# A change to a kernel

A Trainium2 kernel in Tile for eight cores. Each change is traced through the code before it is run; then its result is given, and at the end why.

## The inputs

From the reference program:

~~~python
D_MODEL = 2048
BATCH = 1
SEQ = 256
DEPTH = 1
CHUNK = 64
Q_BLOCK = 128
ROPE_THETA = 10000.0
NORM_EPS = 1e-6
N_HEADS = 16
N_KV_HEADS = 4
HEAD_DIM = 128
ATTN_WIDTH = N_HEADS * HEAD_DIM
KV_WIDTH = N_KV_HEADS * HEAD_DIM
TOPK_MAX = 256
N_IDX_HEADS = 16
IDX_DIM = 64
SSM_EXPAND = 2
SSM_WIDTH = SSM_EXPAND * D_MODEL
SSM_HEAD_DIM = 64
SSM_HEADS = SSM_WIDTH // SSM_HEAD_DIM
SSM_GROUPS = 8
SSM_STATE = 128
CONV_WIDTH = 4
CONV_CH = SSM_WIDTH + 2 * SSM_GROUPS * SSM_STATE
D_FF = -(-8 * D_MODEL // (3 * 256)) * 256
IN_SIZES = (ATTN_WIDTH, KV_WIDTH, KV_WIDTH, N_IDX_HEADS * IDX_DIM, IDX_DIM, N_IDX_HEADS, SSM_WIDTH, CONV_CH, SSM_HEADS)
IN_COLS = sum(IN_SIZES)
kernel_name = 'hybrid_dsa_ssd_block'
_drawn_inputs = setup_float32
def setup_float32(seed: int = 0) -> dict:
    key = jax.random.key(0)
    ks = jax.random.split(key, 20)
    f32 = jnp.float32
    L = DEPTH
    def nrm(k, shape, fan_in):
        return jax.random.normal(k, shape, f32) * (fan_in ** -0.5)
    def gain(k, shape):
        return 1.0 + 0.02 * jax.random.normal(k, shape, f32)
    dt0 = jnp.exp(jax.random.uniform(ks[8], (L, SSM_HEADS), f32, minval=math.log(1e-3), maxval=math.log(1e-1)))
    return {
        'x': jax.random.normal(ks[0], (BATCH, SEQ, D_MODEL), f32),
        'w_in': nrm(ks[1], (L, D_MODEL, IN_COLS), D_MODEL),
        'w_gate': nrm(ks[2], (L, D_MODEL, 2 * D_MODEL), D_MODEL),
        'w_attn_branch': nrm(ks[3], (L, ATTN_WIDTH, D_MODEL), ATTN_WIDTH),
        'w_ssm_branch': nrm(ks[4], (L, SSM_WIDTH, D_MODEL), SSM_WIDTH),
        'w_out': nrm(ks[5], (L, D_MODEL, D_MODEL), D_MODEL),
        'conv_w': nrm(ks[6], (L, CONV_WIDTH, CONV_CH), CONV_WIDTH),
        'conv_b': 0.02 * jax.random.normal(ks[7], (L, CONV_CH), f32),
        'dt_bias': dt0 + jnp.log(-jnp.expm1(-dt0)),
        'a_log': jnp.log(jax.random.uniform(ks[9], (L, SSM_HEADS), f32, minval=1.0, maxval=16.0)),
        'd_skip': 1.0 + 0.1 * jax.random.normal(ks[10], (L, SSM_HEADS), f32),
        'g_ssm_norm': gain(ks[11], (L, SSM_WIDTH)),
        'g_mix': gain(ks[12], (L, D_MODEL)),
        'g_ffn': gain(ks[13], (L, D_MODEL)),
        'w_ffn_in': nrm(ks[14], (L, D_MODEL, 2 * D_FF), D_MODEL),
        'w_ffn_out': nrm(ks[15], (L, D_FF, D_MODEL), D_FF),
        'g_final': gain(ks[16], (D_MODEL,)),
    }
def setup_float32(seed=0):
    import zlib
    import numpy as np
    out = dict(_drawn_inputs(seed))
    spreads = {}
    factors = {'conv_b': 3.793, 'g_ssm_norm': 5.338, 'g_ffn': 4.174, 'g_final': 2.904}
    for name, (base, spread) in spreads.items():
        noise = np.random.default_rng([zlib.crc32(name.encode()), seed]).standard_normal(out[name].shape)
        drawn = base * np.exp(spread * noise) if base else spread * noise
        out[name] = __import__('jax').numpy.asarray(drawn.astype(out[name].dtype))
    for name, factor in factors.items():
        out[name] = (out[name] * factor).astype(out[name].dtype)
    return out
def setup_inputs():
    return {k: jnp.asarray(v).astype(jnp.bfloat16) for k, v in setup_float32(0).items()}
~~~

## The kernel

This version passes the check below. Parts that the changes do not touch are left out, as marked.

~~~python
import numpy as np
from contextlib import ExitStack
from concourse import mybir
import concourse.bass as bass
ACT = mybir.ActivationFunctionType
ALU = mybir.AluOpType
AX = mybir.AxisListType
BF = mybir.dt.bfloat16
F32 = mybir.dt.float32
SH = ("core_a", "core_b", "hbm")
GROUP = [list(range(8))]
EPS = 1e-6
NEG = -1e30
SENT = -3e38
O_K, O_V, O_QI, O_KI, O_Z, O_X, O_DT = 2048, 2560, 3072, 4096, 4176, 8272, 14416
def input_shard_spec():
    return {
        "w_attn_branch": (None, None, SH),
        "w_ssm_branch": (None, SH, None),
        "w_out": (None, None, SH),
        "w_ffn_out": (None, SH, None),
        "dt_bias": (None, SH),
        "a_log": (None, SH),
        "d_skip": (None, SH),
        "g_ssm_norm": (None, SH),
        "g_ffn": (None, SH),
    }
def _bf16(a):
    import ml_dtypes
    return np.ascontiguousarray(a).astype(ml_dtypes.bfloat16)
def _rope_table(dim):
    t = np.arange(256, dtype=np.float32)
    inv = (10000.0 ** (-np.arange(0, dim, 2, dtype=np.float32) / dim)).astype(np.float32)
    ang = t[:, None] * inv[None, :]
    cs = np.stack([np.cos(ang), np.sin(ang)], 1).astype(np.float32)
    return np.ascontiguousarray(cs.reshape(2, 128, 2, dim // 2).transpose(1, 0, 2, 3)).reshape(128, -1)
def kernel(tc, ins, outs):
# ... lines 38 to 40 left out
    W = {k: v[0] for k, v in ins.items() if len(v.shape) == 3}
    x = W["x"]
    V, S, G, T = nc.vector, nc.scalar, nc.gpsimd, nc.tensor
# ... lines 44 to 69 left out
    with ExitStack() as es:
        P = es.enter_context(tc.sbuf_pool(name="sb", bufs=1))
        PS = es.enter_context(tc.psum_pool(name="ps", bufs=1))
        alias = {"hn": "zs", "h20": "rl0", "h21": "rl1", "dg": "rl0", "mt10": "it1", "mt11": "wk", "mt2": "it2", "red0": "rb", "red1": "qr", "hhi": "irot", "hlo": "iT", "h2s": "qb", "yt0": "rkv", "yt1": "visb", "lmt": "kvall", "hres": "isc", "hT": "isum"}
        def sb(name, shape, dt=BF, tag=None, bufs=1):
            return P.tile(shape, dt, name=name, tag=tag or alias.get(name, name), bufs=bufs)
        def mm():
            return PS.tile([128, 512], F32, name="mm", tag="mm", bufs=4)
        def aux(dt=F32):
            return PS.tile([128, 512 if dt == F32 else 1024], dt, name="aux", tag="aux", bufs=4)
        def send(dst, src, **kw):
            send2([(dst, src)], **kw)
        turn = [0]
        def send2(pairs, **kw):
            dsts = [d for d, _ in pairs]
            stream = ("even", "odd")[turn[0] % 2]
            turn[0] += 1
            with tc.collective(replica_groups=GROUP, shared_outs=dsts, sems=len(pairs), stream=stream) as cc:
                incs = [cc.remote_dma_broadcast_einops(d, src, remote_sem=cc.sems[i], **kw)
                        for i, (d, src) in enumerate(pairs)]
                for i, d in enumerate(dsts):
                    cc.wait_inc(cc.sems[i], incs[i], acquire=[d])
        es.enter_context(tc.manual_schedule())
        SYNC = mybir.DependencyInfo(mybir.DependencyClass.Sync, mybir.DependencyReason.DATA)
# ... lines 94 to 97 left out
        def xload(j, q):
            (nc.sync, nc.scalar)[j].dma_start(out=xnt[:, j, q * 512:(q + 1) * 512],
                                              in_=x[j * 128:(j + 1) * 128, q * 512:(q + 1) * 512])
# ... lines 101 to 117 left out
        gate, skip = [None], [0]
        def wdma(dst, src):
            d = nc.sync.dma_start(out=dst, in_=src)
            if gate[0] is not None and skip[0] > 0:
                skip[0] -= 1
            elif gate[0] is not None:
                tc.add_manual_dep(d.ins, gate[0].ins.name, SYNC, reason="exchange first")
                gate[0] = None
            if len(hist) >= 4:
                tc.add_manual_dep(d.ins, hist[-4].ins.name, SYNC, reason="bounded prefetch")
            hist.append(d)
        NS = 10
        count = [0]
        def slot():
            n = count[0]
            count[0] += 1
            return P.tile([128, 4224], BF, name=f"ws{n}", tag=f"W{n % NS}")
        def load(nk, nc_, parts):
            t = slot()[:, 0:nk * nc_].rearrange("p (k c) -> p k c", k=nk)
            for k0, k1, c0, c1, src in parts:
                wdma(t[:, k0:k1, c0:c1], src)
            return t
        def sl_(r, c, n, h=4, d0=0):
            st = 16 // h
            return [(k, k + st, d0, d0 + n, r[:, k:k + st, bass.ds(c, n)]) for k in range(0, 16, st)]
        def full(r):
            return [(k, k + 4, 0, 256, r[:, k:k + 4, :]) for k in range(0, 16, 4)]
        wq = slot()[:, 0:4096].rearrange("p (k c) -> p k c", k=16)
        for q in range(4):
# ... lines 147 to 193 left out
        V.memset(xr[:, :, 0:3], 0.0)
        wps = mm()
        for _ in range(8):
            T.matmul(wps[:], warm[:, 0:128], warm[:], start=True, stop=True)
        vp = aux(BF)
        T.transpose(vp[0:128, 0:16], gmx[:], ident[0:16, 0:16])
        vt0 = sb("vt0", [128, 16], F32)
        V.tensor_copy(vt0[:], vp[:, 0:16])
        xT = sb("xT", [128, 16, 256], tag="XT")
        ssq4 = sb("ssq4", [128, 2, 2], F32)
        junkt = sb("junkt", [128, 4, 1024], tag="YS")
        def xtr(q):
            for hf in range(2):
                tp = aux(BF)
                for j in range(2):
                    for kk in range(2):
# ... lines 210 to 218 left out
        def xsq(j, hf, eng):
            src = xnt[:, j, hf * 1024:(hf + 1) * 1024]
            if eng is S:
                S.activation(junkt[:, 2 * j + hf, :], src, ACT.Square, accum_out=ssq4[:, hf, j:j + 1])
            else:
                V.scalar_tensor_tensor(junkt[:, 2 * j + hf, :], src, 1.0, src, ALU.mult, ALU.mult,
                                       accum_out=ssq4[:, hf, j:j + 1])
        def tokmm(w, c0, c1, ks, dst, kmajor=True):
            jk = [(j, k) for k in ks for j in range(2)] if kmajor else [(j, k) for j in range(2) for k in ks]
            for j, k in jk:
                T.matmul(dst(j), xT[:, k, j * 128:(j + 1) * 128], w[:, k, c0:c1], start=(k == 0), stop=(k == 15))
        def chmm(wt, ps, xx):
            fs = []
            for b in range(2):
                for k in range(16):
                    fs.append(lambda b=b, k=k: T.matmul(
                        ps[:, b * 256:(b + 1) * 256], wt[:, k, b * 128:(b + 1) * 128], xx[:, k, :],
                        start=(k == 0), stop=(k == 15)))
            return fs
        def run(fs, n=99):
            for _ in range(min(n, len(fs))):
                fs.pop(0)()
        pA = [mm() for _ in range(2)]
        def qmm(q):
            tokmm(wq, 0, 256, range(4 * q, 4 * q + 4), lambda j: pA[j][:, 0:256])
        xtr(0)
        xtr(1)
# ... lines 246 to 261 left out
        for j in range(2):
            V.tensor_scalar(dg[:, j, :], ident, rinv[:, j:j + 1], None, ALU.mult)
        px = mm()
        x01 = chmm(wx01, px, xT)
        run(x01, 14)
        vt = sb("vt", [128, 36], F32)
        vp2 = aux(BF)
        T.transpose(vp2[0:128, 0:36], vecs[0:36, :], ident[0:36, 0:36])
        rp = aux()
        for j in range(2):
            T.matmul(rp[:, j * 128:(j + 1) * 128], onesf[:], dg[:, j, :], start=True, stop=True)
        run(x01)
        rb = sb("rb", [128, 256], F32)
        V.tensor_copy(rb[:], rp[:, 0:256])
# ... lines 276 to 280 left out
        def cwt(w, b):
            c = 6 + 4 * w + b if b < 4 else 22 + 2 * w + (b - 4)
            return vt[:, c:c + 1]
        qb = sb("qb", [128, 2, 256])
        for j in range(2):
            S.activation(qb[:, j, :], pA[j][:, 0:256], ACT.Copy, scale=rinv[:, j:j + 1])
        xa = sb("xa", [128, 6, 256], tag="xa")
        def convA(b0, ps, raw=True):
            if not raw:
                S.activation(xr[:, b0:b0 + 2, 3:259], ps[:].rearrange("p (b t) -> p b t", b=2), ACT.Copy)
            else:
                V.tensor_tensor(xr[:, b0:b0 + 2, 3:259], ps[:].rearrange("p (b t) -> p b t", b=2),
                                rb[:].unsqueeze(1).broadcast_to([128, 2, 256]), ALU.mult)
            c0 = sb("c0", [128, 2, 256], F32, bufs=3)
            for b in range(2):
                S.activation(c0[:, b, :], xr[:, b0 + b, 3:259], ACT.Copy, scale=cwt(3, b0 + b))
            return c0
        def convBs(b0, c0, w):
            t = sb("cp", [128, 2, 256], F32, bufs=2)
            for b in range(2):
                S.activation(t[:, b, :], xr[:, b0 + b, w:w + 256], ACT.Copy, scale=cwt(w, b0 + b))
            G.tensor_tensor(c0[:], c0[:], t[:], ALU.add)
        def convB(b0, c0):
            for w in range(3):
                for b in range(2):
                    V.scalar_tensor_tensor(c0[:, b, :], xr[:, b0 + b, w:w + 256], cwt(w, b0 + b), c0[:, b, :],
                                           ALU.mult, ALU.add)
        def convC(b0, c0):
            for b in range(2):
                S.activation(xa[:, b0 + b, :], c0[:, b, :], ACT.Silu, bias=cbias[:, b0 + b:b0 + b + 1])
        xTn = sb("xTn", [128, 16, 256], tag="XN")
        def norm(ks, eng):
            for k in ks:
                eng.tensor_tensor(xTn[:, k, :], xT[:, k, :], rb[:], ALU.mult)
# ... lines 315 to 317 left out
        scr = sb("scr", [128, 3584], F32, tag="YS")
        def rope(dst, src, nh, tab):
            n = 2 * nh * 64 * 2
            t1 = scr[:, 0:n].rearrange("p (j g d) -> p j g d", j=2, d=64)
            t2 = scr[:, 768:768 + n].rearrange("p (j h two d) -> p j h two d", j=2, h=nh, two=2)
            G.tensor_tensor(t1, src.rearrange("p j (g d) -> p j g d", d=64),
                            tab[:, :, 0, :].unsqueeze(2).broadcast_to([128, 2, 2 * nh, 64]), ALU.mult)
            s5 = src.rearrange("p j (h two d) -> p j h two d", two=2, d=64)
            sbq = tab[:, :, 1, :].unsqueeze(2).broadcast_to([128, 2, nh, 64])
            G.tensor_tensor(t2[:, :, :, 0, :], s5[:, :, :, 1, :], sbq, ALU.mult)
            G.tensor_tensor(t2[:, :, :, 1, :], s5[:, :, :, 0, :], sbq, ALU.mult)
            t15 = t1.rearrange("p j (h two) d -> p j h two d", two=2)
            d5 = dst.rearrange("p j (h two d) -> p j h two d", two=2, d=64)
            G.tensor_tensor(d5[:, :, :, 0, :], t15[:, :, :, 0, :], t2[:, :, :, 0, :], ALU.subtract)
            G.tensor_tensor(d5[:, :, :, 1, :], t15[:, :, :, 1, :], t2[:, :, :, 1, :], ALU.add)
        qr = sb("qr", [128, 2, 256])
        norm(range(10, 16), G)
        pB = mm()
        tokmm(wi, 0, 128, range(16), lambda j: pB[:, j * 216:j * 216 + 128], False)
        tokmm(wi, 128, 216, range(16), lambda j: pB[:, j * 216 + 128:(j + 1) * 216], False)
        pB3 = pB[:, 0:432].rearrange("p (j c) -> p j c", j=2)
        it1 = sb("it1", [128, 2, 6, 32], F32)
# ... lines 340 to 369 left out
        S.activation(aneg[:], dtbf[:, 1, :], ACT.Exp)
        px2 = mm()
        x23 = chmm(wx23, px2, xT)
        run(x23, 16)
        it = aux(BF)
        iT = sb("iT", [128, 2, 256])
        for j in range(2):
            for b in range(2):
                T.transpose(it[:, b * 256 + j * 128: b * 256 + (j + 1) * 128], irot[:, j, b * 128:(b + 1) * 128], ident)
        V.tensor_copy(iT[:], it[:, 0:512].rearrange("p (b t) -> p b t", b=2))
        run(x23, 5)
        isc = sb("isc", [128, 2, 256], F32)
        for j in range(2):
            rls = []
            for h in range(2):
                pd = aux()
                T.matmul(pd[:, 0:256], iT[64 * h:64 * h + 64, 0, j * 128:(j + 1) * 128],
                         iT[64 * h:64 * h + 64, 1, :], start=True, stop=True)
# ... lines 388 to 390 left out
            V.tensor_scalar(isc[:, j, :], rls[0][:], widx[:, j, 0:1], None, ALU.mult)
            gate[0] = V.scalar_tensor_tensor(isc[:, j, :], rls[1][:], widx[:, j, 1:2], isc[:, j, :], ALU.mult, ALU.add)
        run(x23)
        isum = sb("isum", [128, 2, 256], F32)
        send(isum[:], isc[:], rearrange="R (S a) j s -> S (a R) j s")
        rope(qr[:], qb[:], 2, ra)
        skip[0] = 2
# ... lines 398 to 418 left out
        c23 = convA(2, px2)
        pac = aux()
        def ac_matmuls():
            T.matmul(pac[:, 0:16], trif, aa[:].rearrange("p j h -> p (j h)"), start=True, stop=False)
            T.matmul(pac[:, 8:16], onesf[:], aa[:, 0, :], start=False, stop=True)
            T.matmul(pac[0:8, 128:256], aa[:, 0, :], trif, start=True, stop=True)
            T.matmul(pac[0:8, 256:384], aa[:, 0, :], onesf[:], start=True, stop=False)
            T.matmul(pac[0:8, 256:384], aa[:, 1, :], trif, start=False, stop=True)
        pkv = mm()
        for j in range(2):
            for k in range(16):
# ... lines 430 to 437 left out
        kvall = sb("kvall", [128, 8, 2, 128])
        send(kvall[:], kvs[:], repeat="R p j d -> S p R j d")
        nac = sb("nac", [128, 2, 8], F32)
        V.tensor_scalar(nac[:], pac[:, 0:16].rearrange("p (j h) -> p j h", j=2), -1.0, None, ALU.mult)
# ... lines 442 to 448 left out
        V.tensor_tensor(ac72[64:72, :], ac[:], lo1[:], ALU.subtract)
        Em = sb("Em", [128, 8, 384], tag="XNAT")
        def decay(h):
            pe = aux()
            T.matmul(pe[:, 0:256], selb[:, h, :], ac72[:], start=True, stop=False)
            T.matmul(pe[:, 0:128], ident, negm, start=False, stop=True)
            T.matmul(pe[:, 256:384], selb[:, h, :], ac72[:, 128:256], start=True, stop=False)
            T.matmul(pe[:, 256:384], ident, negm, start=False, stop=True)
            S.activation(Em[:, h, 0:256], pe[:, 0:256], ACT.Exp, bias=nac[:, 0, h:h + 1])
            S.activation(Em[:, h, 256:384], pe[:, 256:384], ACT.Exp, bias=nac[:, 1, h:h + 1])
        pz = mm()
        z01 = chmm(wz01, pz, xTn)
        run(z01, 12)
        pis = mm()
        for j in range(2):
            T.matmul(pis[0:32, 0:256], rsum[:, j, :], isum[:, j, :], start=(j == 0), stop=(j == 1))
        pbc = mm()
        bc = chmm(wbc, pbc, xTn)
        for h in range(8):
            decay(h)
            if h in (1, 3, 5):
                convBs(0, c01, h // 2)
            run(z01, 4)
            if not z01:
                run(bc, 4)
        run(bc)
        wf = []
        nf = [0]
        def ldf(n):
            for _ in range(n):
                p = nf[0]
                nf[0] += 1
                g, k0 = p // 4, 4 * (p % 4)
                if p % 3 == 0:
                    wf.append(slot()[:, 0:4224].rearrange("p (k c) -> p k c", c=352))
                o = (p % 3) * 4
                wdma(wf[-1][:, o:o + 4, :], wfr[:, k0:k0 + 4, bass.ds(pid * 704 + ((g % 2) * 5632 + (g // 2) * 352), 352)])
# ... lines 486 to 493 left out
        mask = sb("mask", [128, 2, 256])
        send(mask[:], mb[:], repeat="R (a j) s -> S (R a) j s", sizes={"a": 16})
        kv2 = sb("kv2", [128, 2, 2, 128])
        V.tensor_copy(kv2[:], kvall[:, bass.ds(kvh * 2, 2), :, :])
        gt = sb("gt", [128, 4, 256])
        yz = sb("yz", [128, 4, 256])
        ys = [sb(f"ys{t}", [128, 4, 128]) for t in range(2)]
        spa = sb("spa", [128, 4, 2048], tag="YS")
        def ssmPE(t):
            pv = aux()
            for b in range(4):
                for hh in range(2):
                    h = 2 * b + hh
                    o = pv[64 * hh:64 * hh + 64, b * 128:(b + 1) * 128]
                    T.matmul(o, xdt[:, 0, h, :], Em[:, h, t * 128:(t + 1) * 128], start=True, stop=(t == 0))
                    if t == 1:
                        T.matmul(o, xdt[:, 1, h, :], Em[:, h, 256:384], start=False, stop=True)
            return pv
        def ssmV(t, pv):
            yd = sb("yd", [128, 4, 128], bufs=2)
            tt = slice(t * 128, (t + 1) * 128)
            for b in range(4):
                V.scalar_tensor_tensor(yd[:, b, :], xa[:, b, tt], dsk[:, b:b + 1], pv[:, b * 128:(b + 1) * 128],
                                       ALU.mult, ALU.add)
            V.tensor_tensor(yz[:, :, tt], yd[:], zs[:, :, tt], ALU.mult)
            sq = sb("sq", [128, 4, 128], bufs=2)
            S.activation(sq[:], yz[:, :, tt], ACT.Square)
            return sq
        def ssmN(t, sq):
            pq_ = aux()
            for b in range(4):
                T.matmul(pq_[:, 0:128], onesb[:], sq[:, b, :], start=(b == 0), stop=(b == 3))
            rg = sb("rg", [128, 128], F32, bufs=2)
            S.activation(rg[:], pq_[:, 0:128], ACT.Ln, bias=epsb[:], scale=1.0 / 512)
            S.activation(rg[:], rg[:], ACT.Exp, scale=-0.5)
            return rg
        def ssmY(t, rg):
            for b in range(4):
                V.scalar_tensor_tensor(ys[t][:, b, :], yz[:, b, t * 128:(t + 1) * 128], gnrm[:, b:b + 1], rg[:],
                                       ALU.mult, ALU.mult)
        def ssmb(t):
            for n in range(4):
                po = mm()
                for k in range(4):
                    T.matmul(po[:], ys[t][:, k, :], wb[k // 2][:, k % 2, n * 512:(n + 1) * 512], start=(k == 0), stop=(k == 3))
                if n == 0 or n == 2 and t == 0:
                    V.tensor_copy(spa[:, t, n * 512:(n + 1) * 512], po[:])
                else:
                    gate[0] = S.activation(spa[:, t, n * 512:(n + 1) * 512], po[:], ACT.Copy)
        def sav(t):
            return spa[:, 2 + t, :].rearrange("p (r n) -> p r n", r=8)
        mT = [[sb(f"mT{t}{f}", [128, 128]) for f in range(2)] for t in range(2)]
        mt1 = [sb(f"mt1{t}", [128, 2, 128], F32) for t in range(2)]
        mt2 = sb("mt2", [128, 2, 128], F32)
        def fv(ap, o=0):
            return ap[:, o:o + 256].rearrange("p (f t) -> p f t", f=2)
        S.preload_act_table_set("silu_and_others")
        zs = sb("zs", [128, 4, 256], tag="zs")
        convB(2, c23)
        cbc = convA(4, pbc, False)
        convB(4, cbc)
        S.activation(zs[:, 0:2, :], pz[:].rearrange("p (b t) -> p b t", b=2), ACT.Silu)
        convC(0, c01)
        convC(2, c23)
        pz2 = mm()
        z23 = chmm(wz23, pz2, xTn)
        run(z23, 8)
        tq = aux(BF)
        qkT = sb("qkT", [128, 3, 256])
        for j in range(2):
# ... lines 564 to 566 left out
        S.activation(qkT[:], tq[:, 0:768].rearrange("p (h t) -> p h t", h=3), ACT.Copy)
        run(z23)
        lgs = []
        for j in range(2):
            lg = aux()
            n = 128 * (j + 1)
            for h in range(2):
# ... lines 574 to 578 left out
        S.preload_act_table_set("natural_log_exp_and_others")
        pg0 = mm()
        g0 = chmm(wg0, pg0, xTn)
        run(g0, 10)
        pg = aux()
        T.matmul(pg[:, 0:256], xa[:, 4, 0:128], xa[:, 5, :], start=True, stop=True)
        T.matmul(pg[:, 256:384], xa[:, 4, 128:256], xa[:, 5, 128:256], start=True, stop=True)
# ... lines 586 to 590 left out
        for j in range(2):
# ... lines 592 to 599 left out
            for h in range(2):
                S.activation(pr[:, h, 0:n], lm[:, h, 0:n], ACT.Exp, bias=nmx[:, h:h + 1], accum_out=sm[:, h:h + 1])
            prs.append((pr, sm))
        for h in range(8):
            (V if h < 6 else G).tensor_tensor(Em[:, h, :], Em[:, h, :], gm[:], ALU.mult)
        run(g0, 6)
        xdt = sb("xdt", [128, 2, 8, 64])
        for j in range(2):
            xp = aux(BF)
            for b in range(4):
                T.transpose(xp[:, b * 128:(b + 1) * 128], xa[:, b, j * 128:(j + 1) * 128], ident)
            V.tensor_tensor(xdt[:, j], xp[:, 0:512].rearrange("p (h c) -> p h c", h=8),
                            dt[:, j, :].unsqueeze(2).broadcast_to([128, 8, 64]), ALU.mult)
        for j in range(2):
# ... lines 614 to 617 left out
            for h in range(2):
                V.tensor_scalar(pr[:, h, 0:n], pr[:, h, 0:n], rs[:, h:h + 1], None, ALU.mult)
        pg1 = mm()
        def gate1(t):
            return [lambda b=b, k=k: T.matmul(
                pg1[:, t * 256 + b * 128:t * 256 + (b + 1) * 128], wg1[:, k, b * 128:(b + 1) * 128],
                xTn[:, k, t * 128:(t + 1) * 128], start=(k == 0), stop=(k == 15)) for b in range(2) for k in range(16)]
        run(gate1(0))
        run(g0, 8)
        pv0 = ssmPE(0)
        sq0 = ssmV(0, pv0)
        pv1 = ssmPE(1)
        ptp = aux(BF)
        for j in range(2):
            for h in range(2):
                for sblk in range(j + 1):
                    o = h * 384 + (j * 128 if sblk == 0 else 256)
                    T.transpose(ptp[:, o:o + 128], prs[j][0][:, h, sblk * 128:(sblk + 1) * 128], ident)
        pT = sb("pT", [128, 2, 384])
        V.tensor_copy(pT[:], ptp[:, 0:768].rearrange("p (h t) -> p h t", h=2))
        run(g0)
        g1 = gate1(1)
        run(g1, 4)
        rg0 = ssmN(0, sq0)
        sq1 = ssmV(1, pv1)
        ssmY(0, rg0)
        ya = sb("ya", [128, 2, 256])
        py = aux()
        for h in range(2):
            T.matmul(py[:, h * 256:(h + 1) * 256], kv2[:, 1, 0, :], pT[:, h, 0:256], start=True, stop=False)
            T.matmul(py[:, h * 256 + 128:(h + 1) * 256], kv2[:, 1, 1, :], pT[:, h, 256:384], start=False, stop=True)
        gate[0] = S.activation(ya[:], py[:].rearrange("p (h t) -> p h t", h=2), ACT.Copy)
        yaT = sb("yaT", [128, 8, 2, 256], tag="XT")
        send(yaT[:], ya[:], repeat="R p h t -> S p R h t")
        skip[0] = 3
        wo = load(16, 256, full(wor))
        ldf(1)
        run(g1, 20)
        ssmY(1, ssmN(1, sq1))
        run(g1)
        S.preload_act_table_set("silu_and_others")
        ssmb(0)
        send(sav(0), spa[:, 0, :].rearrange("p (s n) -> p s n", s=8), rearrange="R p S n -> S p R n")
        ldf(2)
        ssmb(1)
        S.activation(gt[:, 0:2, :], pg0[:].rearrange("p (b t) -> p b t", b=2), ACT.Tanh, scale=0.5)
        for t in range(2):
            S.activation(gt[:, 2:4, t * 128:(t + 1) * 128], fv(pg1, t * 256), ACT.Tanh, scale=0.5)
        send(sav(1), spa[:, 1, :].rearrange("p (s n) -> p s n", s=8), rearrange="R p S n -> S p R n")
        red = [sb(f"red{t}", [128, 256 - 128 * t]) for t in range(2)]
        def reduce(t):
            with nc.allow_low_precision("sum of bf16 partials, accumulated in fp32"):
                V.tensor_reduce(red[t][:], sav(t)[:, :, 0:256 - 128 * t].rearrange("p r n -> p n r"), AX.X, ALU.add)
        def ssmg(t, f0, f1, src):
            V.scalar_tensor_tensor(mt2[:, f0:f1, :], gt[:, 2 + f0:2 + f1, t * 128:(t + 1) * 128], 1.0, src,
                                   ALU.add, ALU.mult)
        def redT(t):
            pm = aux(BF)
            nf = 2 - t
            for f in range(nf):
                T.transpose(pm[:, f * 128:(f + 1) * 128], red[t][:, f * 128:(f + 1) * 128], ident)
            ssmg(t, 0, nf, pm[:, 0:128 * nf].rearrange("p (f t) -> p f t", t=128))
        def attn(t, mid):
            for f in range(2):
                pbr = aux()
                for k in range(16):
                    if (f, k) in mid:
                        mid[f, k]()
                    T.matmul(pbr[:, 0:128], wa[:, k, f * 128:(f + 1) * 128],
                             yaT[:, k // 2, k % 2, t * 128:(t + 1) * 128], start=(k == 0), stop=(k == 15))
                if f == 1:
                    merge(t, 0)
                V.scalar_tensor_tensor(mt1[t][:, f, :], gt[:, f, t * 128:(t + 1) * 128], 1.0, pbr[:, 0:128],
                                       ALU.add, ALU.mult)
        def merge(t, f):
            gate[0] = V.tensor_tensor(mT[t][f][:], mt1[t][:, f, :], mt2[:, f, :], ALU.add)
        reduce(0)
        attn(0, {(1, 10): lambda: redT(0)})
        merge(0, 1)
        ldf(1)
        reduce(1)
        def sum1():
            pm1 = mm()
            for r in range(8):
                T.matmul(pm1[:, 0:128], sav(1)[:, r, 128:256], ident, start=(r == 0), stop=(r == 7))
            ssmg(1, 1, 2, pm1[:, 0:128].unsqueeze(1))
        attn(1, {(1, 1): sum1, (1, 12): lambda: redT(1)})
        merge(1, 1)
        xcp = aux(BF)
        for j in range(2):
            for f in range(2):
                T.transpose(xcp[:, f * 256 + j * 128: f * 256 + (j + 1) * 128], xc[:, j, f * 128:(f + 1) * 128], ident)
        xcT = sb("xcT", [128, 2, 256])
        V.tensor_copy(xcT[:], xcp[:, 0:512].rearrange("p (f t) -> p f t", f=2))
        xg = sb("xg", [128, 2, 256])
        gh = sb("gh", [128, 2], F32)
        V.tensor_scalar(gh[:], gffn, 0.5, None, ALU.mult)
        for f in range(2):
            V.tensor_scalar(xg[:, f, :], xcT[:, f, :], gffn[:, f:f + 1], None, ALU.mult)
        mTa = sb("mTa", [128, 2, 2, 8, 128], tag="XN")
        send2([(mTa[:, t, f], mT[t][f][:]) for t in range(2) for f in range(2)], repeat="R p t -> S p R t")
        S.preload_act_table_set("natural_log_exp_and_others")
        gfb = sb("gfb", [128, 256])
        wfo = [None] * 3
        def ldo(i):
            if i < 2:
                wfo[i] = load(2, 2048, [(k, k + 1, 0, 2048, wfor[256 * i + 128 * k:256 * i + 128 * (k + 1), :].unsqueeze(1))
                                        for k in range(2)])
            else:
                t = slot()[:, 0:4096].rearrange("p (k c) -> p k c", k=2)
                wdma(t[:, 0, :], wfor[512:640, :])
                wdma(t[0:64, 1, :], wfor[640:704, :])
                G.memset(t[64:128, 1, :], 0.0)
                wfo[i] = t
        hT = sb("hT", [128, 2, 256], F32)
        hg = [[sb(f"hg{t}{f}", [128, 128]) for f in range(2)] for t in range(2)]
        hhi = sb("hhi", [128, 2, 256])
        hlo = sb("hlo", [128, 2, 256])
        def split(j):
            jj = slice(j * 128, (j + 1) * 128)
            V.tensor_copy(hhi[:, :, jj], hT[:, :, jj])
            V.tensor_tensor(hlo[:, :, jj], hT[:, :, jj], hhi[:, :, jj], ALU.subtract)
        def scaled(t, f, ph):
            return V.scalar_tensor_tensor(hg[t][f][:], ph[:, 0:128], gh[:, f:f + 1], xg[:, f, t * 128:(t + 1) * 128],
                                          ALU.mult, ALU.add)
        hga = sb("hga", [128, 2, 2, 8, 128], tag="XT")
        for t in range(2):
            tt = slice(t * 128, (t + 1) * 128)
            phs = [mm(), mm()]
            for f, ph in enumerate(phs):
                for k in (*range(0, 16, 2), *range(1, 16, 2)):
                    T.matmul(ph[:, 0:128], wo[:, k, f * 128:(f + 1) * 128], mTa[:, t, k % 2, k // 2, :],
                             start=(k == 0), stop=(k == 15))
                if t == 0:
                    gate[0] = scaled(t, f, ph)
            for f, ph in enumerate(phs):
                V.scalar_tensor_tensor(hT[:, f, tt], ph[:, 0:128], 0.5, xcT[:, f, tt], ALU.mult, ALU.add)
            split(t)
            if t == 0:
                ldf(4)
        nc.sync.dma_start(out=gfb[:], in_=ins["g_final"].rearrange("(q n) -> q n", n=256).unsqueeze(0).broadcast_to([16, 8, 256]))
        rinv2 = sb("rinv2", [128, 2], F32)
        hs2 = sb("hs2", [128, 2], F32)
        hres = sb("hres", [128, 2, 256], F32)
        hssa = sb("hssa", [128, 8, 2], F32)
        hss = sb("hss", [128, 2], F32)
        hn = sb("hn", [128, 2, 256], F32, tag="zs")
        hnp = aux()
        def hnT(j):
            for f in range(2):
                for i, part in enumerate((hhi, hlo)):
                    T.matmul(hnp[:, j * 256 + f * 128: j * 256 + (f + 1) * 128], part[:, f, j * 128:(j + 1) * 128],
                             ident, start=(i == 0), stop=(i == 1))
        hid = sb("hid", [128, 2, 768], tag="xr")
        G.memset(hid[:, :, 704:768], 0.0)
        hidT = sb("hidT", [128, 6, 256], tag="xa")
        def ffnT(j, b0, b1):
            tph = aux(BF)
            for b in range(b0, b1):
                T.transpose(tph[:, b * 128:(b + 1) * 128], hid[:, j, b * 128:(b + 1) * 128], ident)
            V.tensor_copy(hidT[:, b0:b1, j * 128:(j + 1) * 128],
                          tph[:, b0 * 128:b1 * 128].rearrange("p (b t) -> p b t", t=128))
        def ffi(j, c, half, ps, k0=0, k1=16):
            for k in range(k0, k1):
                u = (2 * c + half) * 16 + k
                T.matmul(ps[:, 0:352], hga[:, j, k % 2, k // 2, :], wf[u // 12][:, u % 12, :],
                         start=(k == 0), stop=(k == 15))
        def glu(j, c, pgt, pup):
            sl = sb("sl", [128, 352], F32, bufs=2)
            S.activation(sl[:], pgt[:, 0:352], ACT.Silu, scale=rinv2[:, j:j + 1])
            V.scalar_tensor_tensor(hid[:, j, c * 352:(c + 1) * 352], pup[:, 0:352], rinv2[:, j:j + 1], sl[:],
                                   ALU.mult, ALU.mult)
        pp = sb("pp", [128, 2, 2048], tag="XN")
        yal = sb("yal", [128, 2, 8, 256], tag="XNAT")
        def ffo(j, n, po, k0=0, k1=6):
            w0 = 0
            for i, p in enumerate(po):
                w = 512 if len(po) == 1 else (256, 128, 128)[i]
                for k in range(k0, k1):
                    wk_ = wfoq[k // 2][:, k % 2, n // 2]
                    if j == 1 and n >= 2:
                        rhs = wk_[:, w0 // 64:(w0 + w) // 64, (n - 2) * 64:(n - 1) * 64]
                    else:
                        rhs = wk_[:, 4 * (n % 2):4 * (n % 2) + 4, :]
                    T.matmul(p[:, 0:w], hidT[:, k, j * 128:(j + 1) * 128], rhs, start=(k == 0), stop=(k == 5))
                if k1 == 6:
                    o = pp[:, j, n * 512 + w0:n * 512 + w0 + w]
                    if n % 2 == 0 or len(po) == 3 and i != 1:
                        V.tensor_copy(o, p[:, 0:w])
                    else:
                        gate[0] = S.activation(o, p[:, 0:w], ACT.Copy)
                w0 += w
        al = sb("al", [128, 2, 2, 8, 128], tag="YS")
        def rs(j):
            send2([(al[:, j, m], pp[:, j, m * 1024:(m + 1) * 1024]) for m in range(2)],
                  rearrange="R (S a) (q n) -> S (a q) R n", sizes={"q": 8})
        h2s = sb("h2s", [128, 256], F32)
        def sum0(b):
            n0 = b * 64
            V.tensor_reduce(h2s[:, 128 + n0:192 + n0], al[:, 0, 1, :, n0:n0 + 64].rearrange("p r n -> p n r"),
                            AX.X, ALU.add)
        alh = al[:, 1, 1].rearrange("p r n -> p (r n)").rearrange("p (b r n) -> p b r n", b=2, r=8)
        def fin1(j):
# ... lines 821 to 826 left out
            if j == 1:
                for a8, mc in parts:
                    h1.append(aux()[:, 0:mc.stop - mc.start])
                    T.matmul(h1[-1], idf, hres[:, j, mc], start=True, stop=False)
            for m, (a8, mc) in enumerate(parts):
                if (j, m) == (0, 1):
                    h2 = h2s[:, mc]
# ... lines 834 to 840 left out
                else:
                    h2 = h1[m]
                    for r in range(8):
                        T.matmul(h2, ident, a8[:, r, :], start=False, stop=(r == 7))
                hj = sb("hj", [128, 256])
                if j == 1:
                    S.activation(hj[:, mc], h2, ACT.Square, accum_out=fss[:, m:m + 1])
                elif m == 1:
                    S.activation(hj[:], h2s[:], ACT.Square, accum_out=fss[:, 0:1])
                V.tensor_tensor(yt[:, mc], h2, gfb[:, mc], ALU.mult)
            return yt, fss
        def fin2(j, yt, fss):
            pf = aux()
            nm = 1 + 2 * j
            for m in range(nm):
                T.matmul(pf[:, 0:1], bonesf, fss[:, m:m + 1], start=(m == 0), stop=(m == nm - 1))
            r3 = sb(f"r3{j}", [128, 1], F32)
            S.activation(r3[:], pf[:, 0:1], ACT.Ln, bias=epsb[:], scale=1.0 / 2048)
            S.activation(r3[:], r3[:], ACT.Exp, scale=-0.5)
            yo = sb(f"yo{j}", [128, 256])
            V.tensor_scalar(yo[:], yt[:], r3[:], None, ALU.mult)
            return yo
        def keep(j, rows):
            ov = out[0, j * 128:(j + 1) * 128, :].rearrange("(r a) (q n) -> a q r n", r=8, q=8)
            for i, (a0, a1) in enumerate(rows):
                keep.last = (nc.sync, nc.scalar)[i % 2].dma_start(
                    out=ov[a0:a1].rearrange("a q r n -> (a q) r n"), in_=yal[8 * a0:8 * a1, j])
        pgt, pup = mm(), mm()
        stream = ("even", "odd")[turn[0] % 2]
        turn[0] += 1
        with tc.collective(replica_groups=GROUP, shared_outs=[*(hga[:, t, f] for t in range(2) for f in range(2)), hssa[:]],
                           sems=5, stream=stream) as cc:
            def give(i, dst, src, pat):
                return dst, cc.sems[i], cc.remote_dma_broadcast_einops(dst, src, remote_sem=cc.sems[i], repeat=pat)
            def scaled_out(t):
                return [give(2 * t + f, hga[:, t, f], hg[t][f][:], "R p t -> S p R t") for f in range(2)]
            for dst, sem, inc in scaled_out(0):
                cc.wait_inc(sem, inc, acquire=[dst])
            hnT(0)
            ffi(0, 0, 0, pgt, 0, 6)
            hnT(1)
            V.tensor_copy(hn[:], hnp[:].rearrange("p (j f) -> p j f", j=2))
            for j in range(2):
                hj = sb("hj", [128, 256])
                S.activation(hj[:], hn[:, j, :], ACT.Square, accum_out=hss[:, j:j + 1])
            for f, ph in enumerate(phs):
                gate[0] = scaled(1, f, ph)
            for dst, sem, inc in [give(4, hssa[:], hss[:], "R p j -> S p R j"), *scaled_out(1)]:
                cc.wait_inc(sem, inc, acquire=[dst])
        ldf(16 - nf[0])
        ldo(0)
        ldo(1)
        ldo(2)
        wfoq = [w.rearrange("p k (q m c) -> p k m q c", q=8, m=2) for w in wfo]
        V.tensor_reduce(hs2[:], hssa[:].rearrange("p r j -> p j r"), AX.X, ALU.add)
        S.activation(rinv2[:], hs2[:], ACT.Ln, bias=epsb[:], scale=1.0 / 2048)
        S.activation(rinv2[:], rinv2[:], ACT.Exp, scale=-0.5)
        S.preload_act_table_set("silu_and_others")
        for j, c in ((0, 0), (1, 0), (0, 1)):
            if (j, c) != (0, 0):
                pgt, pup = mm(), mm()
            ffi(j, c, 0, pgt, 0 if (j, c) != (0, 0) else 6)
            ffi(j, c, 1, pup)
            if (j, c) == (0, 0):
                send(hres[:], hn[:], rearrange="R (S a) j f -> S (a R) j f")
            glu(j, c, pgt, pup)
        pgt = mm()
        ffi(1, 1, 0, pgt, 0, 9)
        ffnT(0, 0, 6)
        ffi(1, 1, 0, pgt, 9, 16)
        ffnT(1, 0, 2)
        pup = mm()
        ffi(1, 1, 1, pup, 0, 9)
        p01 = [[mm()], [aux()]]
        for k0, k1 in ((0, 4), (4, 6)):
            for n in (0, 1):
                ffo(0, n, p01[n], k0, k1)
        for n in (2, 3):
            ffo(0, n, [mm()])
        rs(0)
        ffi(1, 1, 1, pup, 9)
        glu(1, 1, pgt, pup)
        sum0(0)
        S.preload_act_table_set("natural_log_exp_and_others")
        pos = [[mm()], [mm()]]
        for n in (0, 1):
            ffo(1, n, pos[n], 0, 2)
        ffnT(1, 2, 6)
        sum0(1)
        V.tensor_tensor(h2s[:, 128:256], h2s[:, 128:256], hres[:, 0, 128:256], ALU.add)
        pos += [[mm()], [mm(), aux(), aux()]]
        for n in (2, 3):
            ffo(1, n, pos[n], 0, 2)
        f0 = fin1(0)
        stream = ("even", "odd")[turn[0] % 2]
        turn[0] += 1
        with tc.collective(replica_groups=GROUP, shared_outs=[al[:, 1], yal[:, 0]], sems=4, stream=stream) as cc:
            def give(i, dst, src, **kw):
                return dst, cc.sems[i], cc.remote_dma_broadcast_einops(dst, src, remote_sem=cc.sems[i], **kw)
            def part(i, dst, c0, c1):
                return give(i, dst, pp[:, 1, c0:c1], rearrange="R (S a) (q n) -> S (a q) R n", sizes={"q": 8})
            ffo(1, 0, pos[0], 2)
            yo0 = fin2(0, *f0)
            gs = [give(3, yal[:, 0], yo0[:], repeat="R p n -> S p R n")]
            ffo(1, 1, pos[1], 2)
            gs.append(part(0, al[:, 1, 0], 0, 1024))
            for b in range(2):
                ffo(1, 2 + b, pos[2 + b], 2)
                gs.append(part(1 + b, alh[:, b], 1024 + 512 * b, 1536 + 512 * b))
            for dst, sem, inc in gs:
                cc.wait_inc(sem, inc, acquire=[dst])
        f1 = fin1(1)
        keep(0, [(0, 16)])
        tc.add_manual_dep(keep.last.ins, gate[0].ins.name, SYNC, reason="exchange first")
        yo1 = fin2(1, *f1)
        rows = [(0, 3), (3, 6), (6, 10), (10, 14), (14, 16)]
        send2([(yal[8 * a0:8 * a1, 1], yo1[8 * a0:8 * a1, :]) for a0, a1 in rows], repeat="R p n -> S p R n")
        keep(1, rows)
~~~

## The check

Each version is built for the chip and then run in the instruction-level simulator with its race detector on. The run must end, and the outputs must be finite and agree with the reference within bounds. A version can fail by a data race, a semaphore race, a deadlock, NaN or inf, wrong values, a read of memory that it has not written, or a refusal by the build. The simulator fills memory that was never written with NaN and refuses most reads of bytes that still belong to an earlier tile. Tile gives a tile its slot at its first write; tiles of one tag take their slots in the order in which the code first writes them, while other ready work may be reordered; a deadlock over slots is found when the kernel is built. The race detector takes semaphore waits and drains, with what follows from them, as order. Queue order serves between TensorE's matmuls and transposes, except in the row-tile case below; on another engine it does not order a compute instruction's write after an earlier compute instruction's read, whatever the distance. It also counts as data races, when nothing orders them, two engines on one PSUM bank and 32-partition quadrant, reads included; two matmuls from different row tiles of one tiling mode into one bank and quadrant; and two Pool instructions in which different Q7 cores both read or both write the same 16 partitions, the cores being counted from each operand's start partition. A wait on an engine's compute instruction covers its earlier compute instructions. Most reads of SBUF or PSUM bytes last written under another tensor's name are refused, padding included.

## Change 1, to the kernel above

~~~diff
--- before.py
+++ after.py
@@ -533,7 +533,7 @@
                                        ALU.mult, ALU.mult)
         def ssmb(t):
             for n in range(4):
-                po = mm()
+                po = (mm, aux)[n % 2]()
                 for k in range(4):
                     T.matmul(po[:], ys[t][:, k, :], wb[k // 2][:, k % 2, n * 512:(n + 1) * 512], start=(k == 0), stop=(k == 3))
                 if n == 0 or n == 2 and t == 0:
@@ -637,7 +637,7 @@
         V.tensor_copy(pT[:], ptp[:, 0:768].rearrange("p (h t) -> p h t", h=2))
         run(g0)
         g1 = gate1(1)
-        run(g1, 4)
+        run(g1, 7)
         rg0 = ssmN(0, sq0)
         sq1 = ssmV(1, pv1)
         ssmY(0, rg0)
@@ -652,7 +652,7 @@
         skip[0] = 3
         wo = load(16, 256, full(wor))
         ldf(1)
-        run(g1, 20)
+        run(g1, 17)
         ssmY(1, ssmN(1, sq1))
         run(g1)
         S.preload_act_table_set("silu_and_others")
@@ -663,7 +663,6 @@
         S.activation(gt[:, 0:2, :], pg0[:].rearrange("p (b t) -> p b t", b=2), ACT.Tanh, scale=0.5)
         for t in range(2):
             S.activation(gt[:, 2:4, t * 128:(t + 1) * 128], fv(pg1, t * 256), ACT.Tanh, scale=0.5)
-        send(sav(1), spa[:, 1, :].rearrange("p (s n) -> p s n", s=8), rearrange="R p S n -> S p R n")
         red = [sb(f"red{t}", [128, 256 - 128 * t]) for t in range(2)]
         def reduce(t):
             with nc.allow_low_precision("sum of bf16 partials, accumulated in fp32"):
@@ -691,17 +690,33 @@
                                        ALU.add, ALU.mult)
         def merge(t, f):
             gate[0] = V.tensor_tensor(mT[t][f][:], mt1[t][:, f, :], mt2[:, f, :], ALU.add)
+        mTa = sb("mTa", [128, 2, 2, 8, 128], tag="XN")
+        stream = ("even", "odd")[turn[0] % 2]
+        turn[0] += 1
+        hga = sb("hga", [128, 2, 2, 8, 128], tag="XNAT")
+        hssa = sb("hssa", [128, 8, 2], F32)
+        blk = ExitStack()
+        cc = blk.enter_context(tc.collective(
+            replica_groups=GROUP, shared_outs=[sav(1), *(b[:, t, f] for b in (mTa, hga) for t in range(2) for f in range(2)),
+                                               hssa[:]], sems=10, stream=stream))
+        inc1 = cc.remote_dma_broadcast_einops(sav(1), spa[:, 1, :].rearrange("p (s n) -> p s n", s=8),
+                                              remote_sem=cc.sems[4], rearrange="R p S n -> S p R n")
+        def mt_out(t):
+            return [(mTa[:, t, f], cc.sems[2 * t + f], cc.remote_dma_broadcast_einops(
+                mTa[:, t, f], mT[t][f][:], remote_sem=cc.sems[2 * t + f], repeat="R p t -> S p R t")) for f in range(2)]
         reduce(0)
-        attn(0, {(1, 10): lambda: redT(0)})
+        attn(0, {(1, 15): lambda: redT(0)})
         merge(0, 1)
         ldf(1)
+        gs = mt_out(0)
+        cc.wait_inc(cc.sems[4], inc1, acquire=[sav(1)])
         reduce(1)
         def sum1():
             pm1 = mm()
             for r in range(8):
                 T.matmul(pm1[:, 0:128], sav(1)[:, r, 128:256], ident, start=(r == 0), stop=(r == 7))
             ssmg(1, 1, 2, pm1[:, 0:128].unsqueeze(1))
-        attn(1, {(1, 1): sum1, (1, 12): lambda: redT(1)})
+        attn(1, {(1, 1): sum1, (1, 15): lambda: redT(1)})
         merge(1, 1)
         xcp = aux(BF)
         for j in range(2):
@@ -714,8 +729,10 @@
         V.tensor_scalar(gh[:], gffn, 0.5, None, ALU.mult)
         for f in range(2):
             V.tensor_scalar(xg[:, f, :], xcT[:, f, :], gffn[:, f:f + 1], None, ALU.mult)
-        mTa = sb("mTa", [128, 2, 2, 8, 128], tag="XN")
-        send2([(mTa[:, t, f], mT[t][f][:]) for t in range(2) for f in range(2)], repeat="R p t -> S p R t")
+        gs = [gs, mt_out(1)]
+        def arrive(g):
+            for dst, sem, inc in g:
+                cc.wait_inc(sem, inc, acquire=[dst])
         S.preload_act_table_set("natural_log_exp_and_others")
         gfb = sb("gfb", [128, 256])
         wfo = [None] * 3
@@ -740,8 +757,12 @@
         def scaled(t, f, ph):
             return V.scalar_tensor_tensor(hg[t][f][:], ph[:, 0:128], gh[:, f:f + 1], xg[:, f, t * 128:(t + 1) * 128],
                                           ALU.mult, ALU.add)
-        hga = sb("hga", [128, 2, 2, 8, 128], tag="XT")
+        def give(i, dst, src, pat):
+            return dst, cc.sems[i], cc.remote_dma_broadcast_einops(dst, src, remote_sem=cc.sems[i], repeat=pat)
+        def scaled_out(t):
+            return [give(5 + 2 * t + f, hga[:, t, f], hg[t][f][:], "R p t -> S p R t") for f in range(2)]
         for t in range(2):
+            arrive(gs[t])
             tt = slice(t * 128, (t + 1) * 128)
             phs = [mm(), mm()]
             for f, ph in enumerate(phs):
@@ -755,11 +776,11 @@
             split(t)
             if t == 0:
                 ldf(4)
+                gh0 = scaled_out(0)
         nc.sync.dma_start(out=gfb[:], in_=ins["g_final"].rearrange("(q n) -> q n", n=256).unsqueeze(0).broadcast_to([16, 8, 256]))
         rinv2 = sb("rinv2", [128, 2], F32)
         hs2 = sb("hs2", [128, 2], F32)
         hres = sb("hres", [128, 2, 256], F32)
-        hssa = sb("hssa", [128, 8, 2], F32)
         hss = sb("hss", [128, 2], F32)
         hn = sb("hn", [128, 2, 256], F32, tag="zs")
         hnp = aux()
@@ -788,7 +809,7 @@
             V.scalar_tensor_tensor(hid[:, j, c * 352:(c + 1) * 352], pup[:, 0:352], rinv2[:, j:j + 1], sl[:],
                                    ALU.mult, ALU.mult)
         pp = sb("pp", [128, 2, 2048], tag="XN")
-        yal = sb("yal", [128, 2, 8, 256], tag="XNAT")
+        yal = sb("yal", [128, 2, 8, 256], tag="XT")
         def ffo(j, n, po, k0=0, k1=6):
             w0 = 0
             for i, p in enumerate(po):
@@ -866,27 +887,19 @@
                 keep.last = (nc.sync, nc.scalar)[i % 2].dma_start(
                     out=ov[a0:a1].rearrange("a q r n -> (a q) r n"), in_=yal[8 * a0:8 * a1, j])
         pgt, pup = mm(), mm()
-        stream = ("even", "odd")[turn[0] % 2]
-        turn[0] += 1
-        with tc.collective(replica_groups=GROUP, shared_outs=[*(hga[:, t, f] for t in range(2) for f in range(2)), hssa[:]],
-                           sems=5, stream=stream) as cc:
-            def give(i, dst, src, pat):
-                return dst, cc.sems[i], cc.remote_dma_broadcast_einops(dst, src, remote_sem=cc.sems[i], repeat=pat)
-            def scaled_out(t):
-                return [give(2 * t + f, hga[:, t, f], hg[t][f][:], "R p t -> S p R t") for f in range(2)]
-            for dst, sem, inc in scaled_out(0):
-                cc.wait_inc(sem, inc, acquire=[dst])
-            hnT(0)
-            ffi(0, 0, 0, pgt, 0, 6)
-            hnT(1)
-            V.tensor_copy(hn[:], hnp[:].rearrange("p (j f) -> p j f", j=2))
-            for j in range(2):
-                hj = sb("hj", [128, 256])
-                S.activation(hj[:], hn[:, j, :], ACT.Square, accum_out=hss[:, j:j + 1])
-            for f, ph in enumerate(phs):
-                gate[0] = scaled(1, f, ph)
-            for dst, sem, inc in [give(4, hssa[:], hss[:], "R p j -> S p R j"), *scaled_out(1)]:
-                cc.wait_inc(sem, inc, acquire=[dst])
+        arrive(gh0)
+        hnT(0)
+        ffi(0, 0, 0, pgt, 0, 6)
+        hnT(1)
+        V.tensor_copy(hn[:], hnp[:].rearrange("p (j f) -> p j f", j=2))
+        for j in range(2):
+            hj = sb("hj", [128, 256])
+            S.activation(hj[:], hn[:, j, :], ACT.Square, accum_out=hss[:, j:j + 1])
+        for f, ph in enumerate(phs):
+            gate[0] = scaled(1, f, ph)
+        for dst, sem, inc in [give(9, hssa[:], hss[:], "R p j -> S p R j"), *scaled_out(1)]:
+            cc.wait_inc(sem, inc, acquire=[dst])
+        blk.close()
         ldf(16 - nf[0])
         ldo(0)
         ldo(1)
~~~

### Trace

1. The diff, hunk by hunk.
 - `ssmb`: `po` alternates between tag `mm` and tag `aux` (4 PSUM banks each).
 - `run(g1, 4)` becomes 7 and `run(g1, 20)` becomes 17.
 - The separate send of `sav(1)` is removed.
 - `mTa` (XN), `hga` (now XNAT) and `hssa` are created early. One collective `blk` with 10 semaphores covers `sav(1)`, `mTa`, `hga` and `hssa`; `inc1` uses sem 4 and `mt_out` uses 0 to 3.
 - `redT` moves to k=15 in both `attn` calls; `mt_out(0)` and the wait for `sav(1)` precede `reduce(1)`.
 - `send2` of `mTa` is replaced by `mt_out(1)` and `arrive`.
 - `give` and `scaled_out` move up, with sems 5 to 8; `arrive(gs[t])` heads each trip.
 - `gh0 = scaled_out(0)` follows `ldf(4)`; the later `hssa` line goes.
 - `yal` moves to XT.
 - The old five-semaphore block becomes straight code, ended by `blk.close()`.

2. PSUM in `ssmb`. `aux()` defaults to F32 and 512 columns, so `po[:]` is one 2 KiB bank, as `mm()` was. Live `mm` tiles are `pg0` and `pg1`, held until the Tanh lines after `ssmb(1)`, leaving two banks. Trip n=0 takes mm and V copies it; n=1 takes aux and S copies it; n=2 takes mm, with V for t=0 and S for t=1; n=3 takes aux and S copies it. Each tile has one reader, already queued behind its own matmuls. The earlier aux tiles (`py`, `pq_`, `ptp`) have their readers earlier in the code. No reader waits on a later `po`, so no slot cycle arises; two live tiles never share a bank.

3. The `g1` count. `gate1(1)` holds 2·16 = 32 matmuls. Formerly 4 + 20 + 8; now 7 + 17 + 8. The remainder is 8 in both, and `run(g1)` drains it before the Tanh reads `pg1`. Does a changed cut break accumulation? The Trainium skill's PSUM page states that `first_mm` clears the bits of the whole bank in the quadrants written. The b=0 group ends at matmul 16 before b=1 starts, and `gate1(0)` has ended. What lies at the new cuts goes to other banks. The sums stand.

4. XN: `xTn`, `mTa`, `pp`. `mTa` is now taken before `attn`. The printed readers of `xTn` are `chmm` groups and `gate1`; the last is `run(g1)`, before `ssmb(0)`. All are traced before `blk` opens, so the collective's claim on `mTa` can wait on them without waiting on itself. `pp` is first written by `ffo`, after the `wo` matmuls have read `mTa`.

5. XNAT: `xnt`, `Em`, then `hga`; XT: `xT`, `yaT`, `yal`. Could remote writes of `hga` land on live data? `Em` is last read in `ssmPE(1)`, before `blk`. In the old place, XT, `yaT` would still be read by `attn`, so an early claim there would have waited on code inside the block; the swap removes that. `yal` in XT follows `yaT`, last read in `attn(1)`, and is shared only in the final block. `hga` is 2·2·8·128·2 = 8192 bytes, the size of `yal`, and `xT` is 16·256·2 = 8192, so neither tag grows. The creation of `xc` is left out; in the old code too `Em` occupied XNAT while `xc` waited for its transpose, and nothing printed puts it in that tag.

6. `sav(1)`. `inc1` is issued after `ssmb(1)` wrote `spa[:, 1, :]`. `reduce(0)` reads only `sav(0)`, whose own send was waited on. `cc.wait_inc(cc.sems[4], inc1, acquire=[sav(1)])` stands before `reduce(1)` and before `sum1`, the two readers. Nothing reads `sav(1)` between issue and wait. `al`, also tag YS, is first written by `rs(0)`, well after.

7. `redT` at k=15. In `attn(0, ...)`, f=1, trip k=15: `redT(0)` transposes `red0` into its own aux bank and `ssmg` writes `mt2[:, 0:2]`; matmul 15 follows, then `merge(0, 0)` reads `mt2[:, 0]`. The write still precedes the read. In `attn(1)`: `sum1` writes `mt2[:, 1]` at k=1 after `merge(0, 1)` read it; `redT(1)` writes `mt2[:, 0]` before `merge(1, 0)`. The transposes cannot clear `pbr`'s bits, since `pbr` is another bank.

8. Semaphores. `mt_out(0)`: 0, 1; `mt_out(1)`: 2, 3; `inc1`: 4; `scaled_out(0)`: 5, 6; `scaled_out(1)`: 7, 8; `hssa`: 9. That is ten distinct indices for `sems=10`, each with one broadcast and one wait. Waits: 4 before `reduce(1)`, 0 and 1 at t=0, 2 and 3 at t=1, 5 and 6 in `arrive(gh0)`, then 9, 7, 8, all before `blk.close()`. Each wait takes the full count of the eight cores' broadcasts on its semaphore, which also avoids the two-in-flight hazard that the Trainium skill's DMA page describes.

9. Streams. Formerly `sav(1)`, `mTa` and the `hga` block took three turns; now one. Three and one are both odd, so `hres` and everything after keep their parity, and neighbours still alternate. No `send` occurs between opening and closing `blk`, so no collective nests in it.

10. Sources and names. `mT[0]` is written by both merges before `mt_out(0)`; `mT[1]` likewise. `hg[0]` is written by `scaled(0, f, ph)` before `gh0`; `hg[1]` by `scaled(1, ...)` before `scaled_out(1)`. None is rewritten. `cc` and `give` are late bound, but the final block rebinds them only after the last use here. `gs` is a list of two lists when `arrive(gs[t])` runs.

11. Could the cores wait in a ring? Core A at t=0 needs every peer's `mT[0]`, which needs peers' `ya` and `sav(0)`, already exchanged. `sav(1)` needs only peers' `ssmb(1)`. `hga` part 0 needs their t=0. Each arrival depends on strictly earlier phases. `ldf(1)` and `ldf(4)` keep their places and gates (`merge(0, 1)`, `scaled(0, 1)`), which precede the sends. PE never waits on a later send.

12. The removed block's reads: `hnT`, the first `ffi` (k 0 to 5, `hga[:, 0]`) follow `arrive(gh0)`; `hs2` follows the wait on 9; the t=1 reads follow 7 and 8. The `phs` of t=1 plus `pgt` and `pup` are four `mm` tiles, exactly the tag's four.

13. Weighing. No fault was found. The riskiest access is the remote write of `hga` into `Em`'s old bytes, closed by `ssmPE(1)` preceding the opening of `blk`; next is `sav(1)`, closed by the wait on sem 4. A builder limit on ten semaphores in one collective is the residual doubt. The forecast is a pass.

Verdict before the run: it passes the check (chance of passing: 87 in 100).

### Result

The version passed the check.

## Why change 1 passed

A near version deadlocked:

~~~text
concourse.bass_interp.DeadlockException: Deadlock detected!
Tile hga_1216 (needed by I-1218, InstRemoteDMABroadcastHostgenTriggerAnt from kernel.py::699) is waiting for a slot of tag 'XT' of pool 'sb' (bufs=1); all of that tag's slots are held by yaT_1106.
If the tiles on a line above must be live at the same time, raise bufs= for their tag or give some of them another tag.
Core 0, ins I-1219, InstRegisterAlu from kernel.py::699 deadlocked waiting for instruction I-1218, InstRemoteDMABroadcastHostgenTriggerAnt from kernel.py::699 to start in instruction I-1219
[cut]
~~~

From that version to this one:

~~~diff
--- before.py
+++ after.py
@@ -694,5 +694,5 @@
         stream = ("even", "odd")[turn[0] % 2]
         turn[0] += 1
-        hga = sb("hga", [128, 2, 2, 8, 128], tag="XT")
+        hga = sb("hga", [128, 2, 2, 8, 128], tag="XNAT")
         hssa = sb("hssa", [128, 8, 2], F32)
         blk = ExitStack()
@@ -810,5 +810,5 @@
                                    ALU.mult, ALU.mult)
         pp = sb("pp", [128, 2, 2048], tag="XN")
-        yal = sb("yal", [128, 2, 8, 256], tag="XNAT")
+        yal = sb("yal", [128, 2, 8, 256], tag="XT")
         def ffo(j, n, po, k0=0, k1=6):
             w0 = 0
~~~

The change opens `blk` before `attn`, with `hga` in `shared_outs`. The easiest place to break it is the slot that `hga` takes then. The line that keeps it right is `hga = sb("hga", [128, 2, 2, 8, 128], tag="XNAT")`: the earlier XNAT tile, `Em`, is last read in `ssmPE(1)`, before the block opens. That slot therefore frees without anything from inside the block.

The near version had `tag="XT"` there. Its message says that `hga_1216`, needed by I-1218, waits for an XT slot (bufs=1) held by `yaT_1106`. `yaT` is read by `attn(0, ...)` and `attn(1, ...)`, both after the opening. `attn(1, ...)` runs `sum1`, which reads `sav(1)`, acquired on `inc1`, a send of this same collective. Likely, then, that send stands behind I-1218, I-1218 waits for `yaT`, and `yaT` waits for that send. The message is cut before it shows the whole cycle.

The deciding rule comes from the message: an instruction that needs a tile waits until its tag's slot is free. Tile found the cycle while building, so that version gives no program for a chip.

The trace in hindsight. The forecast was right. Step 5 decided it: `yaT` "would still be read by `attn`, so an early claim there would have waited on code inside the block" fits the near version's message, which names `yaT` as the tile that holds the XT slot.

Step 5 is false in one detail: `yal` is not shared only in the final block, since the closing `send2` shares `yal[:, 1]` too; both come after `attn(1, ...)`, so the verdict does not turn on it. Step 11's "`sav(1)` needs only peers' `ssmb(1)`" leaves out the opening of the collective, where I-1218 waits for the slot of `hga`. Recounted: `hga`, `xT` and `yal` take 8192 bytes each per partition, and `Em` 6144; 7 + 17 + 8 = 32 matmuls; ten distinct semaphore indices, 0 to 9; three turns become one; `phs`, `pgt` and `pup` make four `mm` tiles.

The result settles step 13's doubt about ten semaphores in one collective, and step 11's about a ring of waits, for this build. Step 5's remark on `xc` rested on left-out lines.

To carry over. When a collective is opened earlier, check for each tile in `shared_outs` which tile holds its tag's slot at that point, and whether that tile's last reader comes before the opening or depends on a send inside the block.
